# A change to a kernel

A Trainium2 kernel in raw Bass. Each change is traced through the code before it is run; then its result is given, and at the end why.

## The inputs

From the reference program:

~~~python
D_MODEL = 1024
BATCH = 1
SEQ = 512
DEPTH = 1
PLE_DIM = 256
ATTN_WIDTH = D_MODEL // 2
DIFF_HEADS = 4
DIFF_HEAD_DIM = ATTN_WIDTH // DIFF_HEADS // 2
CONV_WIDTH = D_MODEL // 2
CONV_KERNEL = 31
N_EXPERTS = 32
TOP_K = 4
EXPERT_FF = D_MODEL
SWIGLU_ALPHA = 1.702
SWIGLU_LIMIT = 7.0
Q_BLOCK = 128
MOE_BLOCK = 128
EPS = 1e-5
IN_COLS = 3 * ATTN_WIDTH + 2 * CONV_WIDTH + 2 * D_MODEL
kernel_name = "hybrid_diffattn_conformer_moe_ple"
_drawn_inputs = setup_inputs
def setup_inputs(seed: int = 0) -> dict:
    key = jax.random.key(seed)
    ks = iter(jax.random.split(key, 32))
    def nrm(shape, fan_in):
        return jax.random.normal(next(ks), shape, jnp.float32) * (fan_in ** -0.5)
    def gain(shape):
        return 1.0 + 0.02 * jax.random.normal(next(ks), shape, jnp.float32)
    def small(shape, s=0.02):
        return s * jax.random.normal(next(ks), shape, jnp.float32)
    L, D, E, F = DEPTH, D_MODEL, N_EXPERTS, EXPERT_FF
    return {
        "x": jax.random.normal(next(ks), (BATCH, SEQ, D), jnp.float32),
        "p": jax.random.normal(next(ks), (DEPTH, BATCH, SEQ, PLE_DIM), jnp.float32),
        "g_mix": gain((L, D)),
        "w_in": nrm((L, D, IN_COLS), D),
        "lambda_q1": small((L, DIFF_HEAD_DIM), 0.1),
        "lambda_k1": small((L, DIFF_HEAD_DIM), 0.1),
        "lambda_q2": small((L, DIFF_HEAD_DIM), 0.1),
        "lambda_k2": small((L, DIFF_HEAD_DIM), 0.1),
        "g_subln": gain((L, 2 * DIFF_HEAD_DIM)),
        "w_attn_out": nrm((L, ATTN_WIDTH, D), ATTN_WIDTH),
        "w_dw": nrm((L, CONV_KERNEL, CONV_WIDTH), CONV_KERNEL),
        "b_dw": small((L, CONV_WIDTH)),
        "g_conv_ln": gain((L, CONV_WIDTH)),
        "b_conv_ln": small((L, CONV_WIDTH)),
        "w_conv_out": nrm((L, CONV_WIDTH, D), CONV_WIDTH),
        "w_o": nrm((L, D, D), D),
        "g_ffn": gain((L, D)),
        "w_router": nrm((L, D, E), D),
        "b_router": small((L, E), 0.01),
        "w_gate_up": nrm((L, E, D, 2 * F), D),
        "b_gate_up": small((L, E, 2 * F)),
        "w_down": nrm((L, E, F, D), F),
        "b_down": small((L, E, D)),
        "w_ple": nrm((L, PLE_DIM, D), PLE_DIM),
        "g_ple": gain((L, D)),
        "w_ple_gate": nrm((L, D, D), D),
        "g_final": gain((D,)),
    }
def setup_inputs(seed=0):
    import zlib
    import numpy as np
    out = dict(_drawn_inputs(seed))
    spreads = {}
    factors = {'b_conv_ln': 3.356,
     'b_gate_up': 6.061,
     'b_down': 6.936,
     'g_ple': 131.88,
     'g_final': 22.187,
     'g_conv_ln': 2.7,
     'g_subln': 2.771}
    for name, (base, spread) in spreads.items():
        noise = np.random.default_rng([zlib.crc32(name.encode()), seed]).standard_normal(out[name].shape)
        drawn = base * np.exp(spread * noise) if base else spread * noise
        out[name] = __import__('jax').numpy.asarray(drawn.astype(out[name].dtype))
    for name, factor in factors.items():
        out[name] = (out[name] * factor).astype(out[name].dtype)
    return out
~~~

## The kernel

This version passes the check below. Parts that the changes do not touch are left out, as marked.

~~~python
from contextlib import ExitStack
import concourse.bass as bass
from concourse import mybir
F32 = mybir.dt.float32
F32R = mybir.dt.float32r
I32 = mybir.dt.int32
U32 = mybir.dt.uint32
ALU = mybir.AluOpType
ACT = mybir.ActivationFunctionType
AX_X = mybir.AxisListType.X
P = 128
BANK = 512
EPS = 1e-5
NEG = -1e30
SLOTS = 6
BT = P
def trunk_layer(nc, x, p, g_mix, w_in, lambda_q1, lambda_k1, lambda_q2, lambda_k2, g_subln,
                w_attn_out, w_dw, b_dw, g_conv_ln, b_conv_ln, w_conv_out, w_o, g_ffn,
                w_router, b_router, w_gate_up, b_gate_up, w_down, b_down,
                w_ple, g_ple, w_ple_gate, g_final, out):
    S, D = x.shape[1], x.shape[2]
    AW = w_attn_out.shape[1]
    CW = w_conv_out.shape[1]
    PLE = p.shape[3]
    E = w_router.shape[2]
    F = w_down.shape[2]
    TAPS = w_dw.shape[1]
    HD = g_subln.shape[1]
    H = AW // HD
    QD = HD // 2
    TOP = 4
    TB = S // P
    KD = D // P
    FT = F // P
    CT = CW // P
    PAD = TAPS - 1
    ZW = S + PAD + 2
    MAXB = S * TOP // BT + E
    SCALE = float(QD) ** -0.5
    LAM_INIT = 0.2
    ALPHA, LIMIT = 1.702, 7.0
    NB, KP = 4, 2
    assert (S, D, AW, CW, E, F, H) == (512, 1024, 512, 512, 32, 1024, 4) and TB == 4
    x_t = x.rearrange("a (t q) d -> q (a t) d", q=P)
    p_t = p.rearrange("l a (t q) d -> q (l a t) d", q=P)
    out_t = out.rearrange("a (t q) d -> q (a t) d", q=P)
    u_rows = nc.dram_tensor("u_rows", (S, D), F32, kind="Internal").ap()
    sum_rows = nc.dram_tensor("sum_rows", (S + BT, D), F32, kind="Internal").ap()
# ... lines 49 to 51 left out
    w_o_v = w_o.rearrange("l (k q) n -> q (l k) n", q=P)
    w_ple_v = w_ple.rearrange("l (k q) n -> q (l k) n", q=P)
    w_pg_v = w_ple_gate.rearrange("l (k q) n -> q (l k) n", q=P)
    def cols(view, c):
        return view[:, :, c * 512:(c + 1) * 512]
    dense = [("conv_a", cols(w_in_v, 3)), ("conv_g", cols(w_in_v, 4)), ("q", cols(w_in_v, 0)),
             ("k", cols(w_in_v, 1)), ("v", cols(w_in_v, 2)),
             ("ga0", cols(w_in_v, 5)), ("ao", w_ao_v), ("gb0", cols(w_in_v, 7)), ("co", w_co_v),
             ("ga1", cols(w_in_v, 6)), ("gb1", cols(w_in_v, 8)),
             ("wo0", cols(w_o_v, 0)), ("wo1", cols(w_o_v, 1)), ("ple", w_ple_v)]
    at = {name: i for i, (name, _) in enumerate(dense)}
    uses = [len([i for i in range(len(dense)) if i % SLOTS == s]) for s in range(SLOTS)]
    with ExitStack() as ctx:
        def sb(name, shape, dt=F32):
            return ctx.enter_context(nc.sbuf_tensor(name, shape, dt))
        def sem(name):
            return ctx.enter_context(nc.semaphore(name))
        ps = ctx.enter_context(nc.psum_tensor("ps", [P, 8, BANK], F32))
        ring = sb("ring", [P, SLOTS, 4096])
        X = sb("X", [P, TB * D])
        R1 = sb("R1", [P, 4096])
        gB = [sb("gB0", [P, D]), sb("gB1", [P, D])]
        RW = 2048 + CT * ZW + 2048
        with ExitStack() as first_use:
            UT, R2, R4 = (first_use.enter_context(nc.sbuf_tensor(name, [P, w], F32)) for name, w in
# ... lines 77 to 80 left out
        x_sb = X[:, :].rearrange("p (t d) -> p t d", t=TB)
# ... lines 82 to 86 left out
        vecs = R1[0:TAPS + 3, 0:512]
        lamb = R1[:, 1024:1280].rearrange("p (a n) -> p a n", a=4)
        lprod = R1[:, 1280:1408].rearrange("p (a n) -> p a n", a=2)
        mT = R1[:, :].rearrange("p (k s) -> p k s", k=KD)
        pple = R1[:, :].rearrange("p (t d) -> p t d", t=TB)
# ... lines 92 to 101 left out
        b_dn = R4[0:E, 0:1024]
# ... lines 103 to 113 left out
        def rt(n):
            nonlocal q0
            q0 += n
            return R2[:, q0 - n:q0]
# ... lines 118 to 126 left out
        ident = sb("ident", [P, P])
        ones = sb("ones", [P, P])
        before = sb("before", [P, P])
# ... lines 130 to 133 left out
        gsub = sb("gsub", [P, HD])
        cvec = sb("cvec", [P, CT, TAPS + 3])
# ... lines 136 to 141 left out
        b_rt = sb("b_rt", [P, E])
        w_rt = sb("w_rt", [P, KD, E])
# ... lines 144 to 149 left out
        epsc = sb("epsc", [P, 2])
# ... lines 151 to 163 left out
        gs = sb("gs", [P, TB])
# ... lines 165 to 167 left out
        gdT = R4[0:E, 2048:2560]
# ... lines 169 to 181 left out
        from_c = sb("from_c", [BT, 1], I32)
        to_c = sb("to_c", [BT, 1], I32)
        gate_c = sb("gate_c", [BT, 1])
        x_in = sem("x_in")
        small_in = sem("small_in")
        gains_in = [sem("gain0_in"), sem("gain1_in")]
        p_in = sem("p_in")
        bdn_in = sem("bdn_in")
# ... lines 190 to 200 left out
        setup_tr = sem("setup_tr")
        setup_out = sem("setup_out")
# ... lines 203 to 231 left out
        branch = sem("branch")
        m_ready = sem("m_ready")
        wo_done = sem("wo_done")
# ... lines 235 to 246 left out
        gdT_out = sem("gdT_out")
        bdn = sem("bdn")
        base_ready = sem("base_ready")
        ptr = sem("ptr")
        pT_out = sem("pT_out")
        ple_mm = sem("ple_mm")
        ple_out = sem("ple_out")
# ... lines 254 to 263 left out
        lo_ready = sem("lo_ready")
# ... lines 265 to 272 left out
        hT_ready = sem("hT_ready")
# ... lines 274 to 282 left out
        passed = {"pe": sem("pe_passed"), "pool": sem("pool_passed")}
# ... lines 284 to 289 left out
        SMALL = 11 * 16
        PC = KD // KP
        multiplied = {"conv_a": (proj, 4), "conv_g": (proj, 8), "q": (proj, 12), "k": (proj, 16), "v": (proj, 20),
                      "ga0": (gates, 4), "gb0": (gates, 4), "ga1": (gates, 8), "gb1": (gates, 8),
                      "ao": (branch, 8), "co": (branch, 8), "wo0": (wo_done, 7), "wo1": (wo_done, 8),
                      "ple": (ple_mm, 8)}
        block = ctx.enter_context(nc.Block())
        def slot_of(name):
            return ring[:, at[name] % SLOTS, :]
        def flat(dst, k):
            return dst.rearrange("p (k n) -> p k n", k=k)
        ple_slot = slot_of("ple")
        w_ple_sb = flat(ple_slot[:, 0:2048], PLE // P)
        p_sb = ple_slot[:, 2048:3072].rearrange("p (t d) -> p t d", t=TB)
        pT = ple_slot[:, 3072:4096].rearrange("p (k s) -> p k s", k=PLE // P)
        GUC, DNC = 4, 2
        w_gu_v = w_gate_up.rearrange("l e (k q) n -> q (l e) k n", q=P)
        w_dn_v = w_down.rearrange("l e (k q) n -> q (l e) k n", q=P)
        def expert_chunk(e, c):
            if c < GUC:
                return w_gu_v[:, bass.ds(e, 1), :, c * 512:(c + 1) * 512].rearrange("q e k n -> q (e k) n")
            c -= GUC
            return w_dn_v[:, bass.ds(e, 1), c * 4:(c + 1) * 4, :].rearrange("q e k n -> q (e k) n")
        def chunk_slot(c):
            return flat(ring[:, c, :], 8 if c < GUC else 4)
        @block.sync
        def _(sp):
            sp.dma_start(x_sb, x_t).then_inc(x_in, 16)
            for i, (name, src) in enumerate(dense):
                if i >= SLOTS:
                    sp.wait_ge(*multiplied[dense[i - SLOTS][0]])
                k = src.shape[1]
                n = k * src.shape[2]
                sp.dma_start(flat(slot_of(name)[:, 0:n], k), src).then_inc(ring_in[i % SLOTS], 16)
                if name == "wo1":
                    sp.wait_ge(branch, KD)
                    sp.dma_start(x_sb, x_t).then_inc(x_again, 16)
                if name == "ple":
                    sp.dma_start(p_sb, p_t).then_inc(p_in, 16)
            for c in range(SLOTS):
                lies = max(i for i in range(len(dense)) if i % SLOTS == c)
                sp.wait_ge(*multiplied[dense[lies][0]])
                sp.dma_start(chunk_slot(c), expert_chunk(0, c)).then_inc(ring_in[c], 16)
            sp.wait_ge(tables, 1)
            with sp.Fori(1, E) as e:
                first = sp.value_load(starti[0:1, bass.ds(e, 1)], min_val=1, max_val=MAXB - 1)
                for c in range(SLOTS):
                    if c < GUC:
                        sp.wait_ge(lo_ready, first * (GUC * PC) + (c + 1) * PC)
                    else:
                        sp.wait_ge(down_done, first * DNC + (c + 1 - GUC))
                    sp.dma_start(chunk_slot(c), expert_chunk(e, c)).then_inc(ring_in[c], 16)
            total = sp.value_load(starti[0:1, E:E + 1], min_val=1, max_val=MAXB - 1)
            for c in range(2):
                sp.wait_ge(lo_ready, total * (GUC * PC) + (c + 1) * PC)
                sp.dma_start(flat(ring[:, c, :], KD), cols(w_pg_v, c)).then_inc(ring_in[c], 16)
            sp.wait_ge(y_free, total + 2)
            sp.dma_start(x_sb, sum_rows[0:S, :].rearrange("(t q) d -> q t d", q=P)).then_inc(h2_in, 16)
            for t in range(TB):
                sp.wait_ge(out_ready, t + 1)
                sp.dma_start(out_t[:, t, :], u_tok[:, t, :]).then_inc(out_stored, 16)
            sp.wait_ge(out_stored, 16 * TB)
        @block.gpsimd
        def _(pool):
            n = 0
            def link(ins):
                nonlocal n
                n += 1
                ins.then_inc(pool_step, 1)
                pool.wait_ge(pool_step, n)
# ... lines 360 to 423 left out
        def _(act):
            n = 0
            def link(ins):
                nonlocal n
                n += 1
                ins.then_inc(act_step, 1)
                act.wait_ge(act_step, n)
            def row(v):
                return v.rearrange("(a n) -> a n", a=1) if len(v.shape) == 1 else v
            def load(dst, src):
                act.dma_start(dst, src).then_inc(small_in, 16)
            act.dma_start(gB[0][:, :], g_mix.to_broadcast([P, D])).then_inc(gains_in[0], 16)
            act.dma_start(gB[1][:, :], g_ffn.to_broadcast([P, D])).then_inc(gains_in[1], 16)
            load(R1[0:TAPS, 0:512], w_dw.rearrange("l j c -> (l j) c"))
            load(R1[TAPS:TAPS + 1, 0:512], b_dw)
            load(R1[TAPS + 1:TAPS + 2, 0:512], g_conv_ln)
            load(R1[TAPS + 2:TAPS + 3, 0:512], b_conv_ln)
            for j, v in enumerate((lambda_q1, lambda_k1, lambda_q2, lambda_k2)):
                load(lamb[:, j, :], v.to_broadcast([P, QD]))
            load(gsub[:, :], g_subln.to_broadcast([P, HD]))
            load(b_rt[:, :], b_router.to_broadcast([P, E]))
            load(w_rt[:, :, :], w_router.rearrange("l (k q) e -> q (l k) e", q=P))
            act.wait_ge(consts, 9)
            act.wait_ge(x_in, 16)
            for t in range(TB):
                link(nc.scalar.activation(junk, x_sb[:, t, :], ACT.Square, accum_out=ss[:, t:t + 1]))
            nc.scalar.activation(rs[:, :], ss[:, :], ACT.Sqrt, bias=epsc[:, 0:1], scale=1.0 / D)\
                .then_inc(roots, 1)
            for t in range(TB):
# ... lines 453 to 477 left out
            def exps(i):
                w = (i % TB + 1) * P
                act.wait_ge(maxed, i + 1)
                if i >= 2:
                    act.wait_ge(a_turned, i - 1)
                for c in range(2):
                    nc.scalar.activation(ex[:, i % 2, c, 0:w], ps[:, 4 + 2 * (i % 2) + c, 0:w], ACT.Exp,
                                         bias=nmx[:, i % 2, c:c + 1],
                                         accum_out=den[:, i % 2, c:c + 1]).then_inc(exped, 1)
            def turned_a(i):
                w = (i % TB + 1) * P
                act.wait_ge(a_turned, i + 1)
                if i >= 2:
                    act.wait_ge(pv, i - 1)
                nc.scalar.activation(a_T[:, i % 2, 0:w], ps[:, i % 2, 0:w], ACT.Copy).then_inc(a_out, 1)
            def results(i):
                h, t = i // TB, i % TB
                act.wait_ge(pv, i + 1)
                nc.scalar.activation(o_tok[:, t, h * HD:(h + 1) * HD], ps[:, 2, (i % 4) * P:(i % 4 + 1) * P],
                                     ACT.Copy).then_inc(o_cp, 1)
                act.wait_ge(o_cp, i + 1)
                nc.scalar.activation(ps[:, 2, (i % 4) * P:(i % 4 + 1) * P],
                                     o_tok[:, t, h * HD:(h + 1) * HD],
                                     ACT.Square, accum_out=oss[:, t, h:h + 1]).then_inc(o_sq, 1)
            NI = H * TB
            for i in range(NI + 2):
                if i < NI:
                    exps(i)
                if 1 <= i <= NI:
                    turned_a(i - 1)
                if i >= 2:
                    results(i - 2)
            act.wait_ge(conv_c, CT)
            for t in range(CT):
                nc.scalar.activation(sg[:, t, :], conv[:, t, :], ACT.Square).then_inc(conv_sq, 1)
# ... lines 513 to 547 left out
            act.dma_start(gB[1][:, :], row(g_final).to_broadcast([P, D])).then_inc(gains_in[1], 16)
            act.dma_start(b_dn, b_down.rearrange("l e d -> (l e) d")).then_inc(bdn_in, 16)
            for a in range(2):
                act.dma_start(bgu[a * E:(a + 1) * E, :], b_gate_up.rearrange("l e n -> (l e) n"))\
                    .then_inc(bgu_in, 16)
            act.wait_ge(top_ready, 1)
            nc.scalar.activation(ge[:, :, :], gd[:, :, :], ACT.Exp).then_inc(gexp, 1)
            for k in range(PLE // P):
                act.wait_ge(ptr, k + 1)
                nc.scalar.activation(pT[:, k, :], ps[:, 2 + k, :], ACT.Copy).then_inc(pT_out, 1)
            for i in range(2 * TB):
                act.wait_ge(ple_mm, i + 1)
                nc.scalar.activation(pple[:, i // 2, (i % 2) * 512:(i % 2 + 1) * 512], ps[:, 4 + i % 2, :],
                                     ACT.Copy).then_inc(ple_out, 1)
            act.wait_ge(gd_turned, 1)
            nc.scalar.activation(gdT, ps[0:E, 6, :], ACT.Copy).then_inc(gdT_out, 1)
            act.wait_ge(tables, 1)
            act.wait_ge(bgu_in, 32)
            nc.scalar.activation(bgu_parts, bgu, ACT.Copy).then_inc(bgu_hi, 1)
            def results_out(b, more=0):
                act.wait_ge(cols_ready, b + 1)
                act.wait_ge(y_free, b + 1)
                act.wait_ge(down_done, b * DNC + DNC)
                for h in range(2):
                    nc.scalar.activation(y_sb[:, h * 512:(h + 1) * 512], ps[0:BT, 6 + h, :], ACT.Copy,
                                         scale=gate_c[:, 0:1]).then_inc(y_ready, 1)
# ... lines 574 to 577 left out
                    def hi(p):
                        c = p // PC
                        if p % PC == 0:
                            act.wait_ge(ring_in[c], (e + (uses[c] + 1)) * 16)
                        act.wait_ge(piece_used, b * (GUC * PC) + (p + 1))
                        nc.scalar.activation(w_hi[:, p % NB], chunk_slot(c)[:, p % PC * KP:(p % PC + 1) * KP, :],
                                             ACT.Copy).then_inc(hi_ready, 1)
                    def hT_out(c):
                        act.wait_ge(h_turned, b * GUC + (c + 3))
                        nc.scalar.activation(hT[:, 2 * c:2 * c + 2, :],
                                             ps[:, 2 + c % 2, 0:2 * BT].rearrange("p (k n) -> p k n", k=2),
                                             ACT.Copy).then_inc(hT_ready, 1)
# ... lines 590 to 610 left out
                    nc.scalar.sem_inc(down_in, 1)
            total = act.value_load(starti[0:1, E:E + 1], min_val=1, max_val=MAXB - 1)
            results_out(total)
            act.wait_ge(h2_in, 16)
            act.wait_ge(x_turned, total + 1)
            for t in range(TB):
                link(nc.scalar.activation(junk, x_sb[:, t, :], ACT.Square, accum_out=ss[:, t:t + 1]))
# ... lines 618 to 636 left out
        def _(dve):
            n = 0
            def link(ins):
                nonlocal n
                n += 1
                ins.then_inc(dve_step, 1)
                dve.wait_ge(dve_step, n)
            def norm(src, dst, g):
                for t in range(TB):
                    nc.vector.scalar_tensor_tensor(dst[:, t, :], src[:, t, :], rr[:, t:t + 1], g[:, :],
                                                   ALU.mult, ALU.mult).then_inc(normed, 1)
            dve.wait_ge(roots, 1)
            dve.wait_ge(gains_in[0], 16)
            link(nc.vector.reciprocal(rr[:, :], rs[:, :]))
            norm(x_sb, x_sb, gB[0])
            dve.wait_ge(setup_tr, 1)
            nc.vector.tensor_copy(cvec[:, :, :], ps[:, 0, 0:CT * (TAPS + 3)].rearrange("p (t j) -> p t j", t=CT))\
                .then_inc(setup_out, 1)
            link(nc.vector.tensor_tensor(eye2[:, :], ident[0:2 * E, 0:E], ident[0:2 * E, E:2 * E], ALU.add))
            dve.wait_ge(small_in, SMALL)
            link(nc.vector.tensor_tensor(lprod, lamb[:, 0:4:2, :], lamb[:, 1:4:2, :], ALU.mult))
            nc.vector.tensor_reduce(lam2[:, :], lprod, AX_X, ALU.add).then_inc(lam_dot, 1)
            for t in range(CT):
                dve.wait_ge(proj_out, CT + t + 1)
# ... lines 661 to 677 left out
            def maxes(i):
                w = (i % TB + 1) * P
                s2 = ps[:, 4 + 2 * (i % 2):6 + 2 * (i % 2), :]
                dve.wait_ge(scores, i + 1)
                link(nc.vector.tensor_tensor(s2[:, :, w - P:w], s2[:, :, w - P:w],
                                             cmask[:, :].unsqueeze(1).to_broadcast([P, 2, P]), ALU.add))
                if i >= 2:
                    dve.wait_ge(exped, 2 * (i - 1))
                link(nc.vector.tensor_reduce(mx[:, i % 2, :], s2[:, :, 0:w], AX_X, ALU.max))
                nc.vector.tensor_scalar(nmx[:, i % 2, :], mx[:, i % 2, :], -1.0, None, ALU.mult)\
                    .then_inc(maxed, 1)
            def mix(i):
                w = (i % TB + 1) * P
                b = i % 2
                dve.wait_ge(exped, 2 * i + 2)
                link(nc.vector.reciprocal(rden[:, b, :], den[:, b, :]))
                link(nc.vector.tensor_tensor(nrl[:, b:b + 1], rden[:, b, 1:2], nlam[:, 1:2], ALU.mult))
                link(nc.vector.tensor_scalar(ex[:, b, 0, 0:w], ex[:, b, 0, 0:w], rden[:, b, 0:1], None, ALU.mult))
                nc.vector.scalar_tensor_tensor(ex[:, b, 0, 0:w], ex[:, b, 1, 0:w], nrl[:, b:b + 1],
                                               ex[:, b, 0, 0:w], ALU.mult, ALU.add).then_inc(mixed, 1)
            NI = H * TB
# ... lines 699 to 814 left out
                link(nc.vector.tensor_scalar(sel2[:, a, :], iota[0:2 * E, 0:MAXB], bounds[:, a:a + 1], None,
                                             ALU.is_ge))
            link(nc.vector.tensor_tensor(sel_tab[:, :], sel2[:, 0, :], sel2[:, 1, :], ALU.subtract))
            dve.wait_ge(table, 1)
            tab = ps[0:BT, 7, 0:3 * MAXB].rearrange("p (a b) -> p a b", a=3)
            link(nc.vector.tensor_copy(tabf[:, 0, :], tab[:, 0, :]))
            link(nc.vector.tensor_copy(gate_tab[:, :], tab[:, 1, :]))
            link(nc.vector.tensor_scalar(inval, tab[:, 2, :], -1.0, 1.0, ALU.mult, ALU.add))
            link(nc.vector.scalar_tensor_tensor(tabf[:, 1, :], inval, spare[:, 0:1], tabf[:, 0, :],
                                                ALU.mult, ALU.add))
            link(nc.vector.tensor_copy(from_tab[:, :], tabf[:, 0, :]))
            nc.vector.tensor_copy(to_tab[:, :], tabf[:, 1, :]).then_inc(tables, 1)
            for i in range(2 * TB):
                dve.wait_ge(bdn, i + 1)
                xs = x_sb[:, i // 2, (i % 2) * 512:(i % 2 + 1) * 512]
                nc.vector.tensor_tensor(xs, xs, ps[:, 2 + i % 2, :], ALU.add).then_inc(base_ready, 1)
            dve.wait_ge(tables, 1)
            nc.vector.sem_inc(gu_read, 2)
            nc.vector.sem_inc(lo_ready, GUC * PC)
# ... lines 834 to 838 left out
                def lo(p):
                    c = p // PC
                    dve.wait_ge(hi_ready, b * (GUC * PC) + (p + 1))
                    nc.vector.tensor_tensor(w_lo[:, p % NB], chunk_slot(c)[:, p % PC * KP:(p % PC + 1) * KP, :],
                                            w_hi[:, p % NB].bitcast(F32), ALU.subtract).then_inc(lo_ready, 1)
# ... lines 844 to 874 left out
            norm(x_sb, u_tok, gB[0])
            dve.wait_ge(gains_in[1], 32)
            for i in range(2 * TB):
                t = i // 2
                sl = slice((i % 2) * 512, (i % 2 + 1) * 512)
                dve.wait_ge(pg_sig, i + 1)
                link(nc.vector.tensor_tensor(sg[:, i % 4, :], sg[:, i % 4, :], pple[:, t, sl], ALU.mult))
                nc.vector.tensor_tensor(x_sb[:, t, sl], x_sb[:, t, sl], sg[:, i % 4, :], ALU.add)\
                    .then_inc(h3_half, 1)
            for t in range(TB):
# ... lines 885 to 890 left out
        def _(pe):
            def mm(o, a, b, start, stop, **kw):
                return nc.tensor.matmul(o, a, b, start=start, stop=stop, **kw)
            def arrived(name):
                i = at[name]
                pe.wait_ge(ring_in[i % SLOTS], 16 * (i // SLOTS + 1))
            def turn_rows(src, i):
                t, h = i // 2, i % 2
                for k in range(4):
                    last = nc.tensor.transpose(ps[:, 4 + i % 4, k * P:(k + 1) * P],
                                               src[:, t, (4 * h + k) * P:(4 * h + k + 1) * P], ident[:, :])
                last.then_inc(turned, 1)
            def weights(name, k):
                n = 8 if k == KD else k
                return flat(slot_of(name)[:, 0:n * (4096 // n)], n)
            pe.wait_ge(consts, 9)
            pe.wait_ge(small_in, SMALL)
            for t in range(CT):
                last = nc.tensor.transpose(ps[:, 0, t * (TAPS + 3):(t + 1) * (TAPS + 3)],
                                           vecs[:, t * P:(t + 1) * P], ident[0:TAPS + 3, 0:TAPS + 3])
            last.then_inc(setup_tr, 1)
            for i in range(2 * TB):
                if i % 2 == 0:
                    pe.wait_ge(normed, i // 2 + 1)
                if i >= 4:
                    pe.wait_ge(turned_out, i - 3)
                turn_rows(x_sb, i)
            pe.wait_ge(turned_out, 8)
            pe.wait_ge(setup_out, 1)
            for i in range(20):
                name = ("conv_a", "conv_g", "q", "k", "v")[i // 4]
                if i % 4 == 0:
                    arrived(name)
                if i >= 4:
# ... lines 925 to 934 left out
            NI = H * TB
            def score(i):
                h, t = i // TB, i % TB
                w = (t + 1) * P
                if i >= 2:
                    pe.wait_ge(exped, 2 * (i - 1))
                for c in range(2):
                    last = mm(ps[:, 4 + 2 * (i % 2) + c, 0:w], qT[c * QD:(c + 1) * QD, h, t * P:(t + 1) * P],
                              kT[c * QD:(c + 1) * QD, h, 0:w], True, True)
                last.then_inc(scores, 1)
            def turn_a(i):
                t = i % TB
                pe.wait_ge(mixed, i + 1)
                if i >= 2:
                    pe.wait_ge(a_out, i - 1)
                for k in range(t + 1):
                    last = nc.tensor.transpose(ps[:, i % 2, k * P:(k + 1) * P],
                                               ex[:, i % 2, 0, k * P:(k + 1) * P], ident[:, :])
                last.then_inc(a_turned, 1)
            def apply_v(i):
                h, t = i // TB, i % TB
                pe.wait_ge(a_out, i + 1)
                if i >= 1:
                    pe.wait_ge(o_sq, i)
                for k in range(t + 1):
                    last = mm(ps[:, 2, (i % 4) * P:(i % 4 + 1) * P], a_T[:, i % 2, k * P:(k + 1) * P],
                              v_sb[:, k, h * HD:(h + 1) * HD], k == 0, k == t)
                last.then_inc(pv, 1)
            for i in range(NI + 2):
                if i < NI:
                    score(i)
                if i == 2:
                    pe.wait_ge(conv_tap, TAPS * CT)
                    for t in range(CT):
                        last = mm(ps[:, 3, :], ones[:, :], conv[:, t, :], t == 0, t == CT - 1)
                    last.then_inc(conv_mean, 1)
                if 1 <= i <= NI:
                    turn_a(i - 1)
                if i >= 2:
                    apply_v(i - 2)
            pe.wait_ge(conv_sq, CT)
            for t in range(CT):
                last = mm(ps[:, 3, :], ones[:, :], sg[:, t, :], t == 0, t == CT - 1)
            last.then_inc(conv_var, 1)
            def gate_pair(k):
                b = 4 * ((k + 1) % 2)
                if k >= 2:
                    pe.wait_ge(m_ready, k - 1)
                for c, nm in enumerate(("ga", "gb")):
                    name = f"{nm}{k // 4}"
                    arrived(name)
                    w = weights(name, KD)
                    cs = slice((k % 4) * P, (k % 4 + 1) * P)
                    for j in range(KD):
                        last = mm(ps[:, b + c, :], w[:, j, cs], uT[:, j, :], j == 0, j == KD - 1)
                last.then_inc(gates, 1)
# ... lines 991 to 1014 left out
            def wo(t):
                for h in range(2):
                    i = 2 * t + h
                    arrived(f"wo{h}")
                    if i >= 4:
                        pe.wait_ge(h1_half, i - 3)
                    w = weights(f"wo{h}", KD)
                    for j in range(KD):
                        last = mm(ps[:, i % 4, :], mT[:, j, t * P:(t + 1) * P], w[:, j, :], j == 0, j == KD - 1)
                    last.then_inc(wo_done, 1)
            def turn_u(t):
                pe.wait_ge(normed, TB + t + 1)
                for i in (2 * t, 2 * t + 1):
                    if i >= 4:
                        pe.wait_ge(turned_out, 8 + i - 3)
                    turn_rows(u_tok, i)
# ... lines 1031 to 1040 left out
                    last = mm(ps[:, 0, t * E:(t + 1) * E], uT[:, j, t * P:(t + 1) * P], w_rt[:, j, :],
                              j == 0, j == KD - 1)
            last.then_inc(logits, 1)
            arrived("ple")
            pe.wait_ge(p_in, 16)
            for k in range(PLE // P):
                for t in range(TB):
                    last = nc.tensor.transpose(ps[:, 2 + k, t * P:(t + 1) * P], p_sb[:, t, k * P:(k + 1) * P],
                                               ident[:, :])
                last.then_inc(ptr, 1)
            pe.wait_ge(mask_ready, 1)
            for t in range(TB):
                for a in range(t):
                    mm(ps[:, 1, t * E:(t + 1) * E], ones[:, :], mask[:, a, :], a == 0, False)
                mm(ps[:, 1, t * E:(t + 1) * E], before[:, :], mask[:, t, :], t == 0, True)
            for a in range(TB):
                last = mm(ps[:, 1, TB * E:(TB + 1) * E], ones[:, :], mask[:, a, :], a == 0, a == TB - 1)
            last.then_inc(counts, 1)
            pe.wait_ge(pT_out, 2)
            for i in range(2 * TB):
                t, h = i // 2, i % 2
                if i >= 2:
                    pe.wait_ge(ple_out, i - 1)
                for k in range(PLE // P):
                    last = mm(ps[:, 4 + h, :], pT[:, k, t * P:(t + 1) * P], w_ple_sb[:, k, h * 512:(h + 1) * 512],
                              k == 0, k == PLE // P - 1)
                last.then_inc(ple_mm, 1)
            pe.wait_ge(gd_ready, 1)
            for t in range(TB):
                last = nc.tensor.transpose(ps[0:E, 6, t * P:(t + 1) * P], gdense[:, t, :], ident[:, :])
            last.then_inc(gd_turned, 1)
            pe.wait_ge(onehots, TB)
            tab = ps[0:BT, 7, 0:3 * MAXB]
            for i in range(TB * TOP):
                t, k = i // TOP, i % TOP
                last = mm(tab, oh_j[:, t, k, :], oh_r[:, t, k, :, :].rearrange("p a b -> p (a b)"),
                          i == 0, i == TB * TOP - 1)
            last.then_inc(table, 1)
            pe.wait_ge(gdT_out, 1)
            pe.wait_ge(bdn_in, 16)
            for i in range(2 * TB):
                t, h = i // 2, i % 2
                if i >= 2:
                    pe.wait_ge(base_ready, i - 1)
                mm(ps[:, 2 + h, :], gdT[:, t * P:(t + 1) * P], b_dn[:, h * 512:(h + 1) * 512], True, True)\
                    .then_inc(bdn, 1)
            pe.wait_ge(tables, 1)
            pe.wait_ge(base_ready, 2 * TB)
            pe.wait_ge(ple_out, 2 * TB)
            def turn_x():
                for k in range(KD):
                    last = nc.tensor.transpose(ps[:, 4 + k // 4, (k % 4) * BT:(k % 4 + 1) * BT],
                                               xg[:, k * P:(k + 1) * P], ident[:, :])
                last.then_inc(x_turned, 1)
# ... lines 1095 to 1105 left out
                def turn_h(c):
                    pe.wait_ge(h_ready, b * GUC + (c + 1))
                    pe.wait_ge(hT_ready, b * GUC + (c + 1))
                    nc.tensor.sem_inc(passed["pe"], 1)
                    for k in range(2):
                        last = nc.tensor.transpose(ps[:, 2 + c % 2, k * BT:(k + 1) * BT],
                                                   h_tok[:, c % 2, k * P:(k + 1) * P], ident[:, :])
                    last.then_inc(h_turned, 1)
# ... lines 1114 to 1150 left out
                        pe.wait_ge(gathered, (b + 2) * 16)
                        nc.tensor.sem_inc(passed["pe"], 1)
                        turn_x()
            for i in range(2 * TB):
                if i % 2 == 0:
                    pe.wait_ge(normed, 2 * TB + i // 2 + 1)
                if i >= 4:
# ... lines 1158 to 1170 left out
_INS = ["x", "p", "g_mix", "w_in", "lambda_q1", "lambda_k1", "lambda_q2", "lambda_k2", "g_subln",
# ... lines 1172 to 1174 left out
def kernel(**inputs):
# ... lines 1176 to 1180 left out
    for name in _INS:
        a = np.ascontiguousarray(inputs[name])
        arrays[f"in_{name}"] = a
        args.append(nc.dram_tensor(f"in_{name}", a.shape, mybir.dt.from_np(a.dtype), kind="ExternalInput").ap())
    out = nc.dram_tensor("out_rows", inputs["x"].shape, F32, kind="ExternalOutput").ap()
# ... lines 1186 to 1189 left out
~~~

## The check

Each version is built for the chip and then run in the instruction-level simulator with its race detector on. The run must end, and the outputs must be finite and agree with the reference within bounds. A version can fail by a data race, a semaphore race, a deadlock, NaN or inf, wrong values, a read of memory that it has not written, or a refusal by the build. The simulator fills memory that was never written with NaN and refuses most reads of bytes that still belong to an earlier tile.

## Change 1, to the kernel above

~~~diff
--- before.py
+++ after.py
@@ -58,7 +58,7 @@
              ("k", cols(w_in_v, 1)), ("v", cols(w_in_v, 2)),
              ("ga0", cols(w_in_v, 5)), ("ao", w_ao_v), ("gb0", cols(w_in_v, 7)), ("co", w_co_v),
              ("ga1", cols(w_in_v, 6)), ("gb1", cols(w_in_v, 8)),
-             ("wo0", cols(w_o_v, 0)), ("wo1", cols(w_o_v, 1)), ("ple", w_ple_v)]
+             ("wo0", cols(w_o_v, 0)), ("wo1", cols(w_o_v, 1))]
     at = {name: i for i, (name, _) in enumerate(dense)}
     uses = [len([i for i in range(len(dense)) if i % SLOTS == s]) for s in range(SLOTS)]
     with ExitStack() as ctx:
@@ -291,17 +291,15 @@
         PC = KD // KP
         multiplied = {"conv_a": (proj, 4), "conv_g": (proj, 8), "q": (proj, 12), "k": (proj, 16), "v": (proj, 20),
                       "ga0": (gates, 4), "gb0": (gates, 4), "ga1": (gates, 8), "gb1": (gates, 8),
-                      "ao": (branch, 8), "co": (branch, 8), "wo0": (wo_done, 7), "wo1": (wo_done, 8),
-                      "ple": (ple_mm, 8)}
+                      "ao": (branch, 8), "co": (branch, 8), "wo0": (wo_done, 7), "wo1": (wo_done, 8)}
         block = ctx.enter_context(nc.Block())
         def slot_of(name):
             return ring[:, at[name] % SLOTS, :]
         def flat(dst, k):
             return dst.rearrange("p (k n) -> p k n", k=k)
-        ple_slot = slot_of("ple")
-        w_ple_sb = flat(ple_slot[:, 0:2048], PLE // P)
-        p_sb = ple_slot[:, 2048:3072].rearrange("p (t d) -> p t d", t=TB)
-        pT = ple_slot[:, 3072:4096].rearrange("p (k s) -> p k s", k=PLE // P)
+        w_ple_sb = flat(ring[:, 2, 0:2048], PLE // P)
+        p_sb = flat(ring[:, 2, 2048:3072], TB)
+        pT = flat(ring[:, 2, 3072:4096], PLE // P)
         GUC, DNC = 4, 2
         w_gu_v = w_gate_up.rearrange("l e (k q) n -> q (l e) k n", q=P)
         w_dn_v = w_down.rearrange("l e (k q) n -> q (l e) k n", q=P)
@@ -314,18 +312,31 @@
             return flat(ring[:, c, :], 8 if c < GUC else 4)
         @block.sync
         def _(sp):
-            sp.dma_start(x_sb, x_t).then_inc(x_in, 16)
+            def load(dst, src):
+                sp.dma_start(dst, src).then_inc(small_in, 16)
+            for t in range(TB):
+                sp.dma_start(x_sb[:, t, :], x_t[:, t, :]).then_inc(x_in, 16)
             for i, (name, src) in enumerate(dense):
                 if i >= SLOTS:
                     sp.wait_ge(*multiplied[dense[i - SLOTS][0]])
                 k = src.shape[1]
                 n = k * src.shape[2]
                 sp.dma_start(flat(slot_of(name)[:, 0:n], k), src).then_inc(ring_in[i % SLOTS], 16)
+                if i == 0:
+                    load(R1[0:TAPS, 0:512], w_dw.rearrange("l j c -> (l j) c"))
+                    load(R1[TAPS:TAPS + 1, 0:512], b_dw)
+                    load(R1[TAPS + 1:TAPS + 2, 0:512], g_conv_ln)
+                    load(R1[TAPS + 2:TAPS + 3, 0:512], b_conv_ln)
+                    for j, v in enumerate((lambda_q1, lambda_k1, lambda_q2, lambda_k2)):
+                        load(lamb[:, j, :], v.to_broadcast([P, QD]))
+                    load(gsub[:, :], g_subln.to_broadcast([P, HD]))
+                    load(b_rt[:, :], b_router.to_broadcast([P, E]))
+                    load(w_rt[:, :, :], w_router.rearrange("l (k q) e -> q (l k) e", q=P))
+                if name == "v":
+                    sp.dma_start(gB[1][:, :], g_ffn.to_broadcast([P, D])).then_inc(gains_in[1], 16)
                 if name == "wo1":
                     sp.wait_ge(branch, KD)
                     sp.dma_start(x_sb, x_t).then_inc(x_again, 16)
-                if name == "ple":
-                    sp.dma_start(p_sb, p_t).then_inc(p_in, 16)
             for c in range(SLOTS):
                 lies = max(i for i in range(len(dense)) if i % SLOTS == c)
                 sp.wait_ge(*multiplied[dense[lies][0]])
@@ -343,6 +354,9 @@
             for c in range(2):
                 sp.wait_ge(lo_ready, total * (GUC * PC) + (c + 1) * PC)
                 sp.dma_start(flat(ring[:, c, :], KD), cols(w_pg_v, c)).then_inc(ring_in[c], 16)
+            sp.wait_ge(lo_ready, total * (GUC * PC) + 3 * PC)
+            sp.dma_start(w_ple_sb, w_ple_v).then_inc(p_in, 16)
+            sp.dma_start(p_sb, p_t).then_inc(p_in, 16)
             sp.wait_ge(y_free, total + 2)
             sp.dma_start(x_sb, sum_rows[0:S, :].rearrange("(t q) d -> q t d", q=P)).then_inc(h2_in, 16)
             for t in range(TB):
@@ -430,22 +444,11 @@
                 act.wait_ge(act_step, n)
             def row(v):
                 return v.rearrange("(a n) -> a n", a=1) if len(v.shape) == 1 else v
-            def load(dst, src):
-                act.dma_start(dst, src).then_inc(small_in, 16)
             act.dma_start(gB[0][:, :], g_mix.to_broadcast([P, D])).then_inc(gains_in[0], 16)
-            act.dma_start(gB[1][:, :], g_ffn.to_broadcast([P, D])).then_inc(gains_in[1], 16)
-            load(R1[0:TAPS, 0:512], w_dw.rearrange("l j c -> (l j) c"))
-            load(R1[TAPS:TAPS + 1, 0:512], b_dw)
-            load(R1[TAPS + 1:TAPS + 2, 0:512], g_conv_ln)
-            load(R1[TAPS + 2:TAPS + 3, 0:512], b_conv_ln)
-            for j, v in enumerate((lambda_q1, lambda_k1, lambda_q2, lambda_k2)):
-                load(lamb[:, j, :], v.to_broadcast([P, QD]))
-            load(gsub[:, :], g_subln.to_broadcast([P, HD]))
-            load(b_rt[:, :], b_router.to_broadcast([P, E]))
-            load(w_rt[:, :, :], w_router.rearrange("l (k q) e -> q (l k) e", q=P))
             act.wait_ge(consts, 9)
-            act.wait_ge(x_in, 16)
-            for t in range(TB):
+            link(nc.scalar.activation(gs[:, 0:1], epsc[:, 0:1], ACT.Sqrt))
+            for t in range(TB):
+                act.wait_ge(x_in, 16 * (t + 1))
                 link(nc.scalar.activation(junk, x_sb[:, t, :], ACT.Square, accum_out=ss[:, t:t + 1]))
             nc.scalar.activation(rs[:, :], ss[:, :], ACT.Sqrt, bias=epsc[:, 0:1], scale=1.0 / D)\
                 .then_inc(roots, 1)
@@ -500,13 +503,13 @@
                                      o_tok[:, t, h * HD:(h + 1) * HD],
                                      ACT.Square, accum_out=oss[:, t, h:h + 1]).then_inc(o_sq, 1)
             NI = H * TB
-            for i in range(NI + 2):
+            for i in range(NI + 3):
+                if 2 <= i < NI + 2:
+                    turned_a(i - 2)
                 if i < NI:
                     exps(i)
-                if 1 <= i <= NI:
-                    turned_a(i - 1)
-                if i >= 2:
-                    results(i - 2)
+                if i >= 3:
+                    results(i - 3)
             act.wait_ge(conv_c, CT)
             for t in range(CT):
                 nc.scalar.activation(sg[:, t, :], conv[:, t, :], ACT.Square).then_inc(conv_sq, 1)
@@ -552,13 +555,6 @@
                     .then_inc(bgu_in, 16)
             act.wait_ge(top_ready, 1)
             nc.scalar.activation(ge[:, :, :], gd[:, :, :], ACT.Exp).then_inc(gexp, 1)
-            for k in range(PLE // P):
-                act.wait_ge(ptr, k + 1)
-                nc.scalar.activation(pT[:, k, :], ps[:, 2 + k, :], ACT.Copy).then_inc(pT_out, 1)
-            for i in range(2 * TB):
-                act.wait_ge(ple_mm, i + 1)
-                nc.scalar.activation(pple[:, i // 2, (i % 2) * 512:(i % 2 + 1) * 512], ps[:, 4 + i % 2, :],
-                                     ACT.Copy).then_inc(ple_out, 1)
             act.wait_ge(gd_turned, 1)
             nc.scalar.activation(gdT, ps[0:E, 6, :], ACT.Copy).then_inc(gdT_out, 1)
             act.wait_ge(tables, 1)
@@ -611,6 +607,13 @@
                     nc.scalar.sem_inc(down_in, 1)
             total = act.value_load(starti[0:1, E:E + 1], min_val=1, max_val=MAXB - 1)
             results_out(total)
+            for k in range(PLE // P):
+                act.wait_ge(ptr, k + 1)
+                nc.scalar.activation(pT[:, k, :], ps[:, 2 + k, :], ACT.Copy).then_inc(pT_out, 1)
+            for i in range(2 * TB):
+                act.wait_ge(ple_mm, i + 1)
+                nc.scalar.activation(pple[:, i // 2, (i % 2) * 512:(i % 2 + 1) * 512], ps[:, i % 2, :],
+                                     ACT.Copy).then_inc(ple_out, 1)
             act.wait_ge(h2_in, 16)
             act.wait_ge(x_turned, total + 1)
             for t in range(TB):
@@ -650,7 +653,7 @@
             link(nc.vector.reciprocal(rr[:, :], rs[:, :]))
             norm(x_sb, x_sb, gB[0])
             dve.wait_ge(setup_tr, 1)
-            nc.vector.tensor_copy(cvec[:, :, :], ps[:, 0, 0:CT * (TAPS + 3)].rearrange("p (t j) -> p t j", t=CT))\
+            nc.vector.tensor_copy(cvec[:, :, :], ps[:, 4, 0:CT * (TAPS + 3)].rearrange("p (t j) -> p t j", t=CT))\
                 .then_inc(setup_out, 1)
             link(nc.vector.tensor_tensor(eye2[:, :], ident[0:2 * E, 0:E], ident[0:2 * E, E:2 * E], ALU.add))
             dve.wait_ge(small_in, SMALL)
@@ -815,6 +818,12 @@
                 link(nc.vector.tensor_scalar(sel2[:, a, :], iota[0:2 * E, 0:MAXB], bounds[:, a:a + 1], None,
                                              ALU.is_ge))
             link(nc.vector.tensor_tensor(sel_tab[:, :], sel2[:, 0, :], sel2[:, 1, :], ALU.subtract))
+            def base(i):
+                dve.wait_ge(bdn, i + 1)
+                xs = x_sb[:, i // 2, (i % 2) * 512:(i % 2 + 1) * 512]
+                nc.vector.tensor_tensor(xs, xs, ps[:, 2 + i % 4, :], ALU.add).then_inc(base_ready, 1)
+            for i in range(4):
+                base(i)
             dve.wait_ge(table, 1)
             tab = ps[0:BT, 7, 0:3 * MAXB].rearrange("p (a b) -> p a b", a=3)
             link(nc.vector.tensor_copy(tabf[:, 0, :], tab[:, 0, :]))
@@ -824,10 +833,8 @@
                                                 ALU.mult, ALU.add))
             link(nc.vector.tensor_copy(from_tab[:, :], tabf[:, 0, :]))
             nc.vector.tensor_copy(to_tab[:, :], tabf[:, 1, :]).then_inc(tables, 1)
-            for i in range(2 * TB):
-                dve.wait_ge(bdn, i + 1)
-                xs = x_sb[:, i // 2, (i % 2) * 512:(i % 2 + 1) * 512]
-                nc.vector.tensor_tensor(xs, xs, ps[:, 2 + i % 2, :], ALU.add).then_inc(base_ready, 1)
+            for i in range(4, 2 * TB):
+                base(i)
             dve.wait_ge(tables, 1)
             nc.vector.sem_inc(gu_read, 2)
             nc.vector.sem_inc(lo_ready, GUC * PC)
@@ -878,6 +885,8 @@
                 t = i // 2
                 sl = slice((i % 2) * 512, (i % 2 + 1) * 512)
                 dve.wait_ge(pg_sig, i + 1)
+                if i == 0:
+                    dve.wait_ge(ple_out, 2 * TB)
                 link(nc.vector.tensor_tensor(sg[:, i % 4, :], sg[:, i % 4, :], pple[:, t, sl], ALU.mult))
                 nc.vector.tensor_tensor(x_sb[:, t, sl], x_sb[:, t, sl], sg[:, i % 4, :], ALU.add)\
                     .then_inc(h3_half, 1)
@@ -904,11 +913,6 @@
                 n = 8 if k == KD else k
                 return flat(slot_of(name)[:, 0:n * (4096 // n)], n)
             pe.wait_ge(consts, 9)
-            pe.wait_ge(small_in, SMALL)
-            for t in range(CT):
-                last = nc.tensor.transpose(ps[:, 0, t * (TAPS + 3):(t + 1) * (TAPS + 3)],
-                                           vecs[:, t * P:(t + 1) * P], ident[0:TAPS + 3, 0:TAPS + 3])
-            last.then_inc(setup_tr, 1)
             for i in range(2 * TB):
                 if i % 2 == 0:
                     pe.wait_ge(normed, i // 2 + 1)
@@ -916,8 +920,13 @@
                     pe.wait_ge(turned_out, i - 3)
                 turn_rows(x_sb, i)
             pe.wait_ge(turned_out, 8)
-            pe.wait_ge(setup_out, 1)
             for i in range(20):
+                if i == 4:
+                    pe.wait_ge(small_in, SMALL)
+                    for t in range(CT):
+                        last = nc.tensor.transpose(ps[:, 4, t * (TAPS + 3):(t + 1) * (TAPS + 3)],
+                                                   vecs[:, t * P:(t + 1) * P], ident[0:TAPS + 3, 0:TAPS + 3])
+                    last.then_inc(setup_tr, 1)
                 name = ("conv_a", "conv_g", "q", "k", "v")[i // 4]
                 if i % 4 == 0:
                     arrived(name)
@@ -960,7 +969,7 @@
                     last = mm(ps[:, 2, (i % 4) * P:(i % 4 + 1) * P], a_T[:, i % 2, k * P:(k + 1) * P],
                               v_sb[:, k, h * HD:(h + 1) * HD], k == 0, k == t)
                 last.then_inc(pv, 1)
-            for i in range(NI + 2):
+            for i in range(NI + 3):
                 if i < NI:
                     score(i)
                 if i == 2:
@@ -968,10 +977,10 @@
                     for t in range(CT):
                         last = mm(ps[:, 3, :], ones[:, :], conv[:, t, :], t == 0, t == CT - 1)
                     last.then_inc(conv_mean, 1)
-                if 1 <= i <= NI:
-                    turn_a(i - 1)
-                if i >= 2:
-                    apply_v(i - 2)
+                if 2 <= i < NI + 2:
+                    turn_a(i - 2)
+                if i >= 3:
+                    apply_v(i - 3)
             pe.wait_ge(conv_sq, CT)
             for t in range(CT):
                 last = mm(ps[:, 3, :], ones[:, :], sg[:, t, :], t == 0, t == CT - 1)
@@ -1041,13 +1050,6 @@
                     last = mm(ps[:, 0, t * E:(t + 1) * E], uT[:, j, t * P:(t + 1) * P], w_rt[:, j, :],
                               j == 0, j == KD - 1)
             last.then_inc(logits, 1)
-            arrived("ple")
-            pe.wait_ge(p_in, 16)
-            for k in range(PLE // P):
-                for t in range(TB):
-                    last = nc.tensor.transpose(ps[:, 2 + k, t * P:(t + 1) * P], p_sb[:, t, k * P:(k + 1) * P],
-                                               ident[:, :])
-                last.then_inc(ptr, 1)
             pe.wait_ge(mask_ready, 1)
             for t in range(TB):
                 for a in range(t):
@@ -1056,19 +1058,18 @@
             for a in range(TB):
                 last = mm(ps[:, 1, TB * E:(TB + 1) * E], ones[:, :], mask[:, a, :], a == 0, a == TB - 1)
             last.then_inc(counts, 1)
-            pe.wait_ge(pT_out, 2)
-            for i in range(2 * TB):
-                t, h = i // 2, i % 2
-                if i >= 2:
-                    pe.wait_ge(ple_out, i - 1)
-                for k in range(PLE // P):
-                    last = mm(ps[:, 4 + h, :], pT[:, k, t * P:(t + 1) * P], w_ple_sb[:, k, h * 512:(h + 1) * 512],
-                              k == 0, k == PLE // P - 1)
-                last.then_inc(ple_mm, 1)
             pe.wait_ge(gd_ready, 1)
             for t in range(TB):
                 last = nc.tensor.transpose(ps[0:E, 6, t * P:(t + 1) * P], gdense[:, t, :], ident[:, :])
             last.then_inc(gd_turned, 1)
+            pe.wait_ge(gdT_out, 1)
+            pe.wait_ge(bdn_in, 16)
+            def b_down_sum(i):
+                t, h = i // 2, i % 2
+                mm(ps[:, 2 + i % 4, :], gdT[:, t * P:(t + 1) * P], b_dn[:, h * 512:(h + 1) * 512], True, True)\
+                    .then_inc(bdn, 1)
+            for i in range(4):
+                b_down_sum(i)
             pe.wait_ge(onehots, TB)
             tab = ps[0:BT, 7, 0:3 * MAXB]
             for i in range(TB * TOP):
@@ -1076,17 +1077,11 @@
                 last = mm(tab, oh_j[:, t, k, :], oh_r[:, t, k, :, :].rearrange("p a b -> p (a b)"),
                           i == 0, i == TB * TOP - 1)
             last.then_inc(table, 1)
-            pe.wait_ge(gdT_out, 1)
-            pe.wait_ge(bdn_in, 16)
-            for i in range(2 * TB):
-                t, h = i // 2, i % 2
-                if i >= 2:
-                    pe.wait_ge(base_ready, i - 1)
-                mm(ps[:, 2 + h, :], gdT[:, t * P:(t + 1) * P], b_dn[:, h * 512:(h + 1) * 512], True, True)\
-                    .then_inc(bdn, 1)
+            for i in range(4, 2 * TB):
+                pe.wait_ge(base_ready, i - 3)
+                b_down_sum(i)
             pe.wait_ge(tables, 1)
             pe.wait_ge(base_ready, 2 * TB)
-            pe.wait_ge(ple_out, 2 * TB)
             def turn_x():
                 for k in range(KD):
                     last = nc.tensor.transpose(ps[:, 4 + k // 4, (k % 4) * BT:(k % 4 + 1) * BT],
@@ -1151,6 +1146,24 @@
                         pe.wait_ge(gathered, (b + 2) * 16)
                         nc.tensor.sem_inc(passed["pe"], 1)
                         turn_x()
+            pe.wait_ge(p_in, 32)
+            pe.wait_ge(hT_ready, total * GUC + 2)
+            nc.tensor.sem_inc(passed["pe"], 1)
+            for k in range(PLE // P):
+                for t in range(TB):
+                    last = nc.tensor.transpose(ps[:, 2 + k, t * P:(t + 1) * P], p_sb[:, t, k * P:(k + 1) * P],
+                                               ident[:, :])
+                last.then_inc(ptr, 1)
+            pe.wait_ge(pT_out, 2)
+            for i in range(2 * TB):
+                t, h = i // 2, i % 2
+                if i >= 2:
+                    pe.wait_ge(ple_out, i - 1)
+                for k in range(PLE // P):
+                    last = mm(ps[:, h, :], pT[:, k, t * P:(t + 1) * P], w_ple_sb[:, k, h * 512:(h + 1) * 512],
+                              k == 0, k == PLE // P - 1)
+                last.then_inc(ple_mm, 1)
+            pe.wait_ge(ple_out, 2 * TB)
             for i in range(2 * TB):
                 if i % 2 == 0:
                     pe.wait_ge(normed, 2 * TB + i // 2 + 1)
~~~

### Trace

1. Hunks in order.
   - `dense` and `multiplied` lose "ple".
   - `w_ple_sb`, `p_sb` and `pT` move to ring slot 2.
   - SP: x is loaded as four DMAs on `x_in`. The eleven `small_in` loads and g_ffn (`gains_in[1]`) move here from ACT. The p load moves to the end, and w_ple joins it on `p_in`.
   - ACT: a dummy Sqrt goes into `gs`; `x_in` is waited on per t; the attention loop is re-staggered; the PLE copies move after `results_out(total)` and read banks 0 and 1.
   - DVE: cvec is read from bank 4; `base` uses banks 2 to 5 and is split around the table; `ple_out` is waited on before pple is read.
   - PE: the setup transposes move to i == 4 (bank 4) and the `setup_out` wait goes; attention is re-staggered; PLE moves to the end; `b_down_sum` uses four banks.

2. Ring bookkeeping. `dense` now has 13 entries, indices 0 to 12, with wo1 at 12 in slot 0. Slot 1 holds 1 and 7, so `uses` is [3,2,2,2,2,2], and `lies` for slot 1 is 7 (gb0, `(gates, 4)`). `ring_in[1]` loses one increment and `uses[1]` falls by one with it, so `(e + (uses[c] + 1)) * 16` still matches. This agrees.

3. Slot 2 reuse at the end. PC = 4, GUC = 4. DVE adds 16 to `lo_ready` first, so after `total` blocks it reaches 16·total + 16, and piece p of the last block brings it to 16·total + p + 1. Slot 2's last piece is p = 11, giving 16·total + 12. SP waits for `total * (GUC * PC) + 3 * PC`, the same number. `lo(p)` itself waits for `hi_ready`, so ACT's read is also over. Both new DMAs count on `p_in`, and PE waits for 32, the full sum, so neither can be mistaken for the other. pT is written by ACT only after `ptr`, hence after that wait.

4. PLE on PE. `hT_out(c)` waits for `b*GUC + (c+3)`, a scheme with a head start of 2. If `hT_ready` has the same start, `total * GUC + 2` is the value after every copy, so banks 2 and 3 are free. Each h half needs its gate/up sums read first. PE's definition of `total` is in lines left out, so nothing is concluded from it.
   Banks 0 and 1: for i ≥ 2 the wait `ple_out, i - 1` frees bank i%2. On DVE, pple is read after `ple_out, 2 * TB`.
   Cycle? ACT finishes `results_out(total)`, then waits for `ptr`. PE needs `p_in`, SP needs only `lo_ready` before issuing it, and `y_free` is waited on afterwards. No cycle appears.

5. Attention stagger.
   - Trip i = 2: PE does score(2), then turn_a(0), which waits for `mixed` 1. ACT does turned_a(0) (`a_turned` 1), then exps(2), whose own wait is also `a_turned` 1.
   - Trip 10: turn_a(8) waits for `a_out` 7; turned_a(8) waits for `pv` 7, apply_v(6), done by PE in trip 9; apply_v(7) waits for `a_out` 8 and `o_sq` 7, results(6), done by ACT in trip 9.
   - Trip 18: apply_v(15) and results(15). Ranges 2..17 cover items 0..15.
   Buffers ex, a_T and banks 0 to 2 keep their reuse waits. One question: turn_a(0) now sits behind `conv_tap`, and exps(2) needs it. The tap loop is left out. No cycle is visible in the printed lines.

6. Setup transposes in bank 4. PE reaches i == 4 after `turned_out` 8, so the earlier readers of banks 4 to 7 are done. DVE waits for `setup_tr` and copies. The removed `setup_out` wait protected the old bank; now score(0) is the next printed write to bank 4, with no `exped` wait for i < 2. Whether ACT's `lam_dot` wait, which follows the cvec copy on DVE, reaches PE through `proj_out` lies in left-out lines. This stays open but unproved.

7. `base` and the table. PE issues sums 0 to 3 into banks 2 to 5 before `onehots`; DVE consumes them before `table`. For i = 4 the wait is `base_ready` 1, freeing bank 2; for i = 7 it is 4, freeing bank 5. turn_x uses banks 4 and 5 after `base_ready` 8. Bank 6 (gdT) and bank 7 (tab) stay separate. Closed by `pe.wait_ge(base_ready, i - 3)`.

8. Small loads. 4 + 4 + 3 = 11, and `SMALL = 11 * 16` is waited on whole, so sharing one semaphore is harmless there. g_ffn on SP waits for nothing after "v" and precedes any SP wait (i = 6 is the first), so it cannot be stuck. The dummy Sqrt reads epsc after `consts` and is linked; both operands are SBUF tiles.

9. The split x load. SP issues `sp.dma_start(x_sb[:, t, :], x_t[:, t, :]).then_inc(x_in, 16)` for t = 0..3 with no wait between, so up to four DMAs are in flight on one semaphore. ACT runs `act.wait_ge(x_in, 16 * (t + 1))` and then reads `x_sb[:, t, :]`. Does a value of 16 mean that the t = 0 piece has landed? Each piece spans 128 partitions and so runs on 16 engines, each of which adds 1. The Trainium skill (DMA: Bandwidth & Descriptors) says such engines finish independently, that completion is not first-in first-out per issuing queue, and that with two DMAs in flight on one semaphore an earlier threshold can be filled by the later DMA's early increments. So 16 can be 15 from piece 0 and 1 from piece 1, while eight partitions of piece 0 are still unwritten. The waits at 32 and 48 have the same fault; only 64 is exact. Before the change there was one DMA and one wait at 16.

10. Could another line order it? ACT's only other wait before the Square is `consts`, which does not concern x. Nothing between the four `dma_start` lines makes SP wait. DVE's norm follows `roots`, after the wait at 64, so only the three early squares are exposed. They are exposed at the very start of the kernel.

11. Weighing. The shared `x_in` is met first: three waits that different DMAs' increments can meet, each guarding a read of x_sb. It also permits an unordered read, but the cause is the semaphore. The open bank 4 ordering (step 6) and the `conv_tap` placement (step 5) come later and rest on unseen lines. A checker that treats one queue's DMAs as completing in order would let the version through. The forecast is a semaphore race on `x_in`.

Verdict before the run: it fails with a semaphore race (chance of passing: 29 in 100).

### Result

The version failed with a semaphore race.

~~~text
SemaphoreRace: Activation (I-326) waits for semaphore $100 x_in >= 16, which can be met by SP (I-52) (incremented it to 16) and also by SP (I-55) (incremented it to 64): on hardware the wait may pass after either.
~~~

## Trying a fix

Step 9 found this. Activation's wait `x_in >= 16` is its t = 0 wait; SP (I-52) and SP (I-55) are the first and fourth x loads, whose increments end at 16 and 64. Each piece needs its own semaphore, so that the split stays.

~~~diff
--- before.py
+++ after.py
@@ -183,5 +183,5 @@
         to_c = sb("to_c", [BT, 1], I32)
         gate_c = sb("gate_c", [BT, 1])
-        x_in = sem("x_in")
+        x_in = [sem(f"x_in{t}") for t in range(TB)]
         small_in = sem("small_in")
         gains_in = [sem("gain0_in"), sem("gain1_in")]
@@ -316,5 +316,5 @@
                 sp.dma_start(dst, src).then_inc(small_in, 16)
             for t in range(TB):
-                sp.dma_start(x_sb[:, t, :], x_t[:, t, :]).then_inc(x_in, 16)
+                sp.dma_start(x_sb[:, t, :], x_t[:, t, :]).then_inc(x_in[t], 16)
             for i, (name, src) in enumerate(dense):
                 if i >= SLOTS:
@@ -449,5 +449,5 @@
             link(nc.scalar.activation(gs[:, 0:1], epsc[:, 0:1], ACT.Sqrt))
             for t in range(TB):
-                act.wait_ge(x_in, 16 * (t + 1))
+                act.wait_ge(x_in[t], 16)
                 link(nc.scalar.activation(junk, x_sb[:, t, :], ACT.Square, accum_out=ss[:, t:t + 1]))
             nc.scalar.activation(rs[:, :], ss[:, :], ACT.Sqrt, bias=epsc[:, 0:1], scale=1.0 / D)\
~~~

Each `x_in[t]` now gets 16 from one DMA only, so a wait at 16 means that this piece has landed. The three extra semaphores should fit in the 256 on the core, of which some are reserved. A use of `x_in` in a left-out line would break, though none is likely. The larger risk is a fault that this one hid: nothing printed orders DVE's cvec copy out of bank 4 before score(0). Chance of passing: 69 in 100.

The patched version passed the check.

The run confirms that one semaphore per piece removes the reported race, and it met no second fault; the patched version was not run on a chip. The patch cures the fault: each Square waits for the full count of the load that it reads. The four loads stay in flight together and no part of the change is given up. The forecast's worry over `score(0)` and bank 4 raised no error.

## Why change 1 failed

The Trainium skill (DMA: Bandwidth & Descriptors) gives the rule: a load adds 1 per engine as each finishes, and loads in flight on one semaphore can fill an earlier threshold between them. Before the change, one load had one wait, and its threshold was the full sum. By the same page a chip would be exposed too: a Square could read partitions of its piece that have not landed. That harm was not run.

The trace in hindsight. The forecast was right; step 9 decided it, and step 10 rightly exposes three squares. One slip does not touch the forecast: step 10 calls `consts` ACT's only other wait before the Square, but `link` also makes ACT wait on `act_step` after the dummy Sqrt and after each Square; that semaphore counts ACT's own instructions and orders no load of x. A second slip, in step 1, does not touch it either: of the moved PLE copies only those into pple read banks 0 and 1, while the copies into pT still read `ps[:, 2 + k, :]`, banks 2 and 3. The patched version leaves the attention stagger, the bank 4 transposes, the slot 2 reuse and the late PLE block untouched, so its pass in the simulator settles the doubts of steps 5 and 6 for that check, though not for a chip. Step 4 (`total` on PE, the head start of `hT_ready`), step 5 (the tap loop) and step 6 (`proj_out`) leaned on left-out lines and said so or hedged.

To carry over. When one DMA is split into several that share a semaphore and are issued without a wait between them, check each consumer's threshold: on that shared semaphore only the full sum of all loads in flight shows that a given piece has landed.
